# A change to a kernel

A Trainium2 kernel in Tile for eight cores. Each change is traced through the code before it is run; then its result is given, and at the end why.

## The inputs

From the reference program:

~~~python
D_MODEL = 2048
BATCH = 1
SEQ = 256
DEPTH = 2
N_META = 16
ATTN_HEADS = 16
ATTN_HEAD_DIM = 64
ATTN_WIDTH = ATTN_HEADS * ATTN_HEAD_DIM
Q_BLOCK = 128
CONV_WIDTH = D_MODEL - ATTN_WIDTH
CONV_K = 3
PROJ_WIDTH = 3 * ATTN_WIDTH + ATTN_HEADS + 3 * CONV_WIDTH
S5_GROUP = 16
S5_GROUPS = D_MODEL // S5_GROUP
S5_STATE = 64
S5_MIN_DECAY = 1e-4
S5_DT_MIN = 1e-3
S5_DT_MAX = 1e-1
FFN_HIDDEN = int(math.ceil(8 * D_MODEL / 3 / 256) * 256)
NORM_EPS = 1e-6
N_EVEN = (DEPTH + 1) // 2
N_ODD = DEPTH // 2
kernel_name = "fox_shortconv_s5_hybrid_trunk"
~~~

The reference program's inputs, by name, type and shape, before any split over the cores:

~~~text
x: bfloat16 [1, 256, 2048]
meta_tokens: bfloat16 [16, 2048]
norm_g: bfloat16 [2, 4, 2048]
ab_w_in: bfloat16 [1, 2048, 6160]
ab_b_f: bfloat16 [1, 16]
ab_conv_w: bfloat16 [1, 3, 1024]
ab_conv_b: bfloat16 [1, 1024]
ab_w_o: bfloat16 [1, 2048, 2048]
s5_a_re: bfloat16 [1, 128, 64]
s5_a_im: bfloat16 [1, 128, 64]
s5_log_step: bfloat16 [1, 128]
s5_b_re: bfloat16 [1, 128, 64, 16]
s5_b_im: bfloat16 [1, 128, 64, 16]
s5_c_re: bfloat16 [1, 128, 16, 64]
s5_c_im: bfloat16 [1, 128, 16, 64]
s5_d: bfloat16 [1, 2048]
s5_w_glu1: bfloat16 [1, 2048, 2048]
s5_w_glu2: bfloat16 [1, 2048, 2048]
ffn_w_gate: bfloat16 [2, 2048, 5632]
ffn_w_up: bfloat16 [2, 2048, 5632]
ffn_w_down: bfloat16 [2, 5632, 2048]
~~~

## The kernel

This version passes the check below. Parts that the changes do not touch are left out, as marked.

~~~python
import numpy as np
from concourse import mybir, bass
from concourse.masks import make_identity
AF = mybir.ActivationFunctionType
ALU = mybir.AluOpType
AX = mybir.AxisListType
BF = mybir.dt.bfloat16
F32 = mybir.dt.float32
AXES = ("core_a", "core_b", "hbm")
L = 272
LR = 256
NCH = 34
LNEXP = "natural_log_exp_and_others"
EPS = 1e-6
def input_shard_spec():
    ax = AXES
    return {
# ... lines 18 to 29 left out
        "s5_w_glu1": (None, None, ax),
        "s5_w_glu2": (None, None, ax),
        "ffn_w_gate": (None, None, ax),
        "ffn_w_up": (None, None, ax),
# ... lines 34 to 52 stand in the diff
    GROUP = [list(range(8))]
    out = outs[0]
    def tt(eng, o, a, b, op):
        return eng.tensor_tensor(out=o, in0=a, in1=b, op=op)
    def mul(eng, o, a, b):
        return tt(eng, o, a, b, ALU.mult)
    def add(eng, o, a, b):
        return tt(eng, o, a, b, ALU.add)
    def sub(eng, o, a, b):
        return tt(eng, o, a, b, ALU.subtract)
    def ts(eng, o, a, s1, op0, s2=None, op1=None):
        if op1 is None:
            return eng.tensor_scalar(out=o, in0=a, scalar1=s1, scalar2=None, op0=op0)
        return eng.tensor_scalar(out=o, in0=a, scalar1=s1, scalar2=s2, op0=op0, op1=op1)
    def stt(o, a, s, b, op0, op1):
        return V.scalar_tensor_tensor(out=o, in0=a, scalar=s, in1=b, op0=op0, op1=op1)
    def act(o, a, f, **kw):
        return S.activation(out=o, in_=a, func=f, **kw)
    import contextlib
    stack = contextlib.ExitStack()
    with stack:
        cp = stack.enter_context(tc.sbuf_pool(name="const", bufs=1))
        wp = stack.enter_context(tc.sbuf_pool(name="wts", bufs=1))
        dp = stack.enter_context(tc.sbuf_pool(name="wdp", bufs=1))
        hp = stack.enter_context(tc.sbuf_pool(name="hp", bufs=1))
        ap_ = stack.enter_context(tc.sbuf_pool(name="acts", bufs=1))
        def big(name, shape, dt=BF):
            return ap_.tile(shape, dt, name=name, tag="big", bufs=4)
        def f2(name, shape=None, dt=F32):
            return ap_.tile(shape or [128, 2, L], dt, name=name, tag="f2", bufs=5)
        def f1(name, shape=None, dt=F32):
            return ap_.tile(shape or [128, L], dt, name=name, tag="f1", bufs=14)
        def hb(name, shape=None, dt=BF):
            return ap_.tile(shape or [128, L], dt, name=name, tag="hb", bufs=8)
        def c1(name, shape, dt=F32):
            return ap_.tile(shape, dt, name=name, tag="c1", bufs=6)
        pp = stack.enter_context(tc.psum_pool(name="ps", bufs=1))
        def acc(name, dt=F32):
# ... lines 91 to 97 stand in the diff
        u0 = big("u0", [128, 16, L])
        xj = big("xj", [128, 2, 2048])
        xt = [x01[:, 0, :], x01[:, 1, :], xj[:, 0, :]]
# ... lines 101 to 119 stand in the diff
        colb = {"q": 0, "k": 1024, "v": 2048, "gc": 3072 + 16 + 1024, "xc": 3072 + 16 + 2048, "gb": 3072 + 16}
        slot = {"q": (0, 0), "k": (0, 1), "v": (1, 0), "gc": (1, 1), "xc": (2, 0), "gb": (2, 1)}
        def load_in(n):
# ... lines 123 to 133 stand in the diff
        SY.dma_start(out=cwc[:, 3:4], in_=ins["ab_conv_b"].rearrange("o c -> c o"))
# ... lines 135 to 141 stand in the diff
        SY.dma_start(out=s5ab[8:16, :], in_=ins["s5_a_im"][0].rearrange("(q r) p -> q (r p)", r=2))
        lsb = cp.tile([128, 8], BF, name="lsb")
        lsv = ins["s5_log_step"].rearrange("o (q r) -> r o q", r=2)
        for r in range(2):
            SY.dma_start(out=lsb[64 * r:64 * r + 64, :], in_=lsv[r].broadcast_to([64, 8]))
        bw = cp.tile([128, 2, 8, 16], BF, name="bw")
        for ri, n in enumerate(("s5_b_re", "s5_b_im")):
            bv = ins[n][0].rearrange("(q r) p h -> r p q h", r=2)
            for r in range(2):
                SY.dma_start(out=bw[64 * r:64 * r + 64, ri], in_=bv[r])
        cw_in = cp.tile([128, 2, 2, 64], BF, name="cw_in")
        for ri, n in enumerate(("s5_c_re", "s5_c_im")):
            SY.dma_start(out=cw_in[:, ri], in_=ins[n][0].rearrange("(t g) h p -> (g h) t p", t=2))
# ... lines 155 to 180 stand in the diff
        invd = cp.tile([8, 128], F32, name="invd")
        V.memset(invd[:], 1.0 / 2048.0)
        onesb = cp.tile([128, 1], BF, name="onesb")
# ... lines 184 to 188 left out
        epsc = cp.tile([128, 1], F32, name="epsc")
        V.memset(epsc[:], EPS)
        ones1 = f1("ones1", [2, L])
        V.memset(ones1[:], 1.0)
        hpi = cp.tile([128, 1], F32, name="hpi")
        V.memset(hpi[:], float(np.pi / 2))
# ... lines 195 to 241 stand in the diff
        ts(V, zf[:], zf[:], bfc[:], ALU.add)
        az = f1("az", [2, L])
        act(az[:], zf[:], AF.Abs)
        act(az[:], az[:], AF.Exp, scale=-1.0)
        act(az[:], az[:], AF.Ln, bias=1.0)
        mnz = f1("mnz", [2, L])
        ts(V, mnz[:], zf[:], 0.0, ALU.min)
# ... lines 249 to 312 stand in the diff
        stt(cv[:], zc[:, 2:L + 2], cwf[:, 2:3], cv[:], ALU.mult, ALU.add)
        mul(V, cv[:], cv[:], r0b[:])
# ... lines 315 to 328 stand in the diff
        agS = [ap_.tile([24, L], F32, name=f"agS{i}") for i in range(5)]
# ... lines 330 to 339 stand in the diff
            st = pp.tile([1, 512], F32, name=name, tag="ms", bufs=2)
            for i, s in enumerate(srcs):
                T.matmul(st[0:1, 0:n], lhsT=onesb[:], rhs=s, start=(i == 0), stop=(i == len(srcs) - 1))
            sb = f1("stsb", [1, L])
            V.tensor_copy(out=sb[0:1, 0:n], in_=st[0:1, 0:n])
            return sb
        def bcast_sum(ag, n, name):
            ps = pp.tile([128, 512], F32, name=name, tag="ms", bufs=2)
            T.matmul(ps[:, 0:n], lhsT=invd[:], rhs=ag[0:8, 0:n], start=True, stop=True)
            return ps
        def ag_send(cc, dst, src, sem, pat, **sizes):
            return cc.remote_dma_broadcast_einops(dst, src, remote_sem=sem, repeat=pat, sizes=sizes or None)
        def mixer_out(cc, sems, mps, n, base, agm, agsA, agsB, gi, base_u, hown, pre, extra=None):
# ... lines 353 to 358 left out
            i0 = ag_send(cc, agm[:, :, 0, 0:n], mgg[:, 0, 0:n], sems[0], "R p f -> S p R f")
            sb = colsum([msq[:, t, 0:n] for t in range(2)], n, pre + "cs")
            i1 = ag_send(cc, agsA[0:8, 0:n], sb[0:1, 0:n], sems[1], "R p f -> S (R p) f")
            i2 = ag_send(cc, agm[:, :, 1, 0:n], mgg[:, 1, 0:n], sems[2], "R p f -> S p R f")
            for t in range(2):
                act(mg[:, t, 0:n], mps[t], AF.Copy, scale=Go[:, 4 * gi + 1, t:t + 1])
            if extra:
# ... lines 366 to 383 stand in the diff
            add(V, h1[:, :, 0:n], h1[:, :, 0:n], hown)
            hsq = f1(pre + "hsq", [128, 2, L], BF)
            act(hsq[:, :, 0:n], h1[:, :, 0:n], AF.Square)
            sb2 = colsum([hsq[:, t, 0:n] for t in range(2)], n, pre + "cs2")
            i3 = ag_send(cc, agsB[0:8, 0:n], sb2[0:1, 0:n], sems[3], "R p f -> S (R p) f")
            cc.wait_inc(sems[3], i3, acquire=[agsB[0:8, 0:n]])
# ... lines 390 to 392 left out
            r2 = rstd_from(rp2[:, 0:n], n, "r2")
            return u2, h1, r2, shh
        KORD = [2 * r + t for t in range(2) for r in range(8)]
        def ffn_hidden(cc, sems, u2, r2, n, wgu, agH, pre, extra=None):
            incs = []
            S.preload_act_table_set("silu_and_others")
            def mm(ps, c0, k):
                T.matmul(ps[:, 0:n], lhsT=wgu[:, k, c0:c0 + 128], rhs=u2[:, k, 0:n], start=(k == 0), stop=(k == 15))
            def finish(t, gp, up):
                if t < 5:
                    m, ga, ua, rr = 128, gp[:, 0:n], up[:, 0:n], r2[:, 0:n]
                else:
                    m, ga, ua, rr = 64, gp[0:64, 0:n], gp[64:128, 0:n], r2[64:128, 0:n]
                g1 = f1("g1")
                u1 = f1("u1")
                mul(V, g1[:m, 0:n], ga, r2[:m, 0:n])
                act(g1[:m, 0:n], g1[:m, 0:n], AF.Silu)
                mul(V, u1[:m, 0:n], ua, rr)
                hd = hb("hd")
                mul(V, hd[:m, 0:n], g1[:m, 0:n], u1[:m, 0:n])
                if t < 5:
                    dst = agH[:, 8 * t:8 * t + 8, 0:n]
                    incs.append((ag_send(cc, dst, hd[:, 0:n], sems[t], "R p f -> S p R f"), dst))
                else:
                    dst = agH[:, 40:44, 0:n]
                    incs.append((ag_send(cc, dst, hd[:64, 0:n], sems[t], "R (a p) f -> S (R p) a f", a=4), dst))
            head = [(acc(pre + "g"), acc(pre + "u")) for _ in range(2)]
            for k in KORD:
                for t in range(2):
                    mm(head[t][0], 128 * t, k)
                    mm(head[t][1], 768 + 128 * t, k)
            for t in range(2):
                finish(t, *head[t])
            if extra:
                extra()
            for t in range(2, 6):
                gp = acc(pre + "g")
                up = acc(pre + "u") if t < 5 else None
                for k in KORD:
                    mm(gp, 128 * t, k)
                if t < 5:
# ... lines 434 to 443 stand in the diff
            ab = cp.tile([128, 2, 8], F32, name="ab")
            V.tensor_copy(out=ab[:].rearrange("p a b -> p (a b)"), in_=abp[:, 0:16])
            lam = t("lam")
            ts(V, lam[:], ab[:, 0], -1e-4, ALU.min)
            dl = t("dl")
            act(dl[:], lsb[:], AF.Exp)
            x1, ang = t("x1"), t("ang")
            mul(V, x1[:], lam[:], dl[:])
            mul(V, ang[:], ab[:, 1], dl[:])
            em, po, mk = t("em"), t("po"), t("mk")
            act(em[:], x1[:], AF.Exp)
            ts(V, em[:], em[:], -1.0, ALU.add)
            xs = t("xs")
            ts(V, xs[:], x1[:], -0.4, ALU.max)
            ts(V, po[:], xs[:], 1.0 / 8, ALU.mult, 1.0, ALU.add)
            for d in (7, 6, 5, 4, 3, 2):
                mul(V, po[:], po[:], xs[:])
                ts(V, po[:], po[:], 1.0 / d, ALU.mult, 1.0, ALU.add)
            mul(V, po[:], po[:], xs[:])
            ts(V, mk[:], x1[:], -0.35, ALU.is_ge)
            sub(V, po[:], po[:], em[:])
            mul(V, po[:], po[:], mk[:])
            add(V, em[:], em[:], po[:])
            mag = t("mag")
            ts(V, mag[:], em[:], 1.0, ALU.add)
            kq = t("kq")
            rg = t("rg")
            MAGIC = 12582912.0
            ts(V, kq[:], ang[:], float(1.0 / (2 * np.pi)), ALU.mult)
            ts(V, kq[:], kq[:], MAGIC, ALU.add)
            ts(V, kq[:], kq[:], -MAGIC, ALU.add)
            p1, p2 = 6.28125, 0.0019350051879882812
            p3 = float(2 * np.pi - p1 - p2)
            for c in (p1, p2, p3):
# ... lines 478 to 490 stand in the diff
            nr, ni = t("nr"), t("ni")
            mul(V, nr[:], em[:], cs[:])
            add(V, nr[:], nr[:], cm1[:])
            mul(V, ni[:], mag[:], sn[:])
# ... lines 495 to 508 left out
            bb = cp.tile([128, 2, 8, 16], F32, name="bb")
# ... lines 510 to 518 left out
            pw = cp.tile([128, 2, 9, 8], F32, name="pw")
# ... lines 520 to 548 left out
            RT = cp.tile([128, 2, 8, NCH], F32, name="RT")
# ... lines 550 to 560 left out
            MD = cp.tile([128, 2, 8, 33], F32, name="MD")
            V.tensor_copy(out=MD[:], in_=m8[:].unsqueeze(1).unsqueeze(3).to_broadcast([128, 2, 8, 33]))
            V.memset(MD[:, :, :, 0:1], 0.0)
            CT = cp.tile([128, 2, 8, 16], F32, name="CT")
            cps = msc("cps", BF)
            for ri in range(2):
                for tt_ in range(2):
                    T.transpose(cps[0:64, (ri * 2 + tt_) * 128:(ri * 2 + tt_ + 1) * 128], cw_in[:, ri, tt_, :], identb[:])
            cpv = cps[0:64, 0:512].rearrange("p (a q r h) -> p a q r h", a=2, q=8, r=2)
            for r in range(2):
# ... lines 571 to 579 stand in the diff
            def vh(a, r, n, h):
                return a[:, r, 4 * h:4 * h + 4].unsqueeze(1).to_broadcast([128, n, 4, 16])
            E = V
            bbp = cp.tile([128, 2, 8, 32], BF, name="bbp")
            for r in range(2):
                ts(E, bbp[:, :, :, 16 * r:16 * r + 16], bb[:], padm[:, r:r + 1], ALU.mult)
            for src, n, dst in ((bb, 8, WT), (CT, 9, GD)):
                for ri in range(2):
                    for h in range(2):
# ... lines 589 to 593 left out
                        if dst is WT:
                            wa, wb = [a[:, 0:n].rearrange("p n q h -> p (n q) h").unsqueeze(2).to_broadcast([128, 32, 2, 16]) for a in (ta, tb2)]
                            tt(E, WT[:, ri, h].rearrange("p n q r h -> p (n q) r h"), wa, wb, ALU.add if ri else ALU.subtract)
                        elif ri == 0:
# ... lines 598 to 606 stand in the diff
                for ri in range(2):
                    for dh in range(2):
                        wps = msc("wps", BF)
# ... lines 610 to 615 stand in the diff
                for qq in range(4):
                    q = tt_ * 4 + qq
                    for ri in range(2):
                        T.matmul(kps[32 * qq:32 * qq + 32, 0:128], lhsT=bbp[:, ri, q, :], rhs=GD[:, ri, 0:8, q, :],
                                 start=(ri == 0), stop=(ri == 1), tile_position=(0, 32 * qq))
                kv = kps[:, 0:128].rearrange("p (d h) -> p d h", d=8).unsqueeze(2).to_broadcast([128, 8, 8, 16])
                mv = maskg.unsqueeze(1).unsqueeze(3).to_broadcast([128, 8, 8, 16])
                mul(V, KB[:, tt_], kv, mv)
                k0 = KB[:, tt_, 0].rearrange("p a b -> p (a b)")
# ... lines 625 to 658 stand in the diff
                gv = ins[n][0].rearrange("(k p) c -> p k c", p=128)
                for h in range(2):
# ... lines 661 to 666 stand in the diff
                ts(V, fg[:, t, :], fp[t][:, 0:L], Go[:, 3, t:t + 1], ALU.mult)
                act(fsq[0][:, t, :], fp[t][:, 0:L], AF.Square)
                mul(V, fsq[1][:, t, :], fg[:, t, :], h1[:, t, :])
                act(fsq[2][:, t, :], fp[t][:, 0:L], AF.Square, scale=Go[:, 3, t:t + 1])
            st3 = pp.tile([3, 512], F32, name="st3", tag="ms", bufs=2)
# ... lines 672 to 679 left out
            cc.wait_inc(sm_[6], i3, acquire=[agS[2][:]])
# ... lines 681 to 693 left out
            add(V, h2[:], h2[:], h1[:])
            u6 = f1("u6", [128, 2, L], BF)
            for t in range(2):
                stt(u6[:, t, :], h2[:, t, :], Go[:, 4, t:t + 1], r6[:], ALU.mult, ALU.mult)
            h2g = f1("h2g", [128, 2, LR], BF)
            for t in range(2):
# ... lines 700 to 706 stand in the diff
        u6v = u6[:].rearrange("p t (c j) -> p t c j", j=8)
        spq = [acc(f"sq{i}") for i in range(4)]
        spv = [a[:, 0:136].rearrange("p (r t c) -> p r t c", r=2, t=2) for a in spq]
# ... lines 710 to 732 left out
        V.tensor_tensor_scan(out=fl(zz[:]), data0=fl(MD[:]), data1=fl(vv[:]), initial=0.0, op0=ALU.mult, op1=ALU.add)
# ... lines 734 to 740 left out
        for q in range(8):
            t_, qq = q // 4, q % 4
            for j in range(8):
                for ri in range(2):
                    T.matmul(ypv[t_][32 * qq:32 * qq + 32, :, j], lhsT=CW[:, ri, j, q, :], rhs=xs_[:, ri, q, :],
                             start=False, stop=(q % 4 == 3 and j == 7 and ri == 1), tile_position=(0, 32 * qq), skip_group_check=True)
        gl = f1("gl", [128, 2, LR], BF)
        for t in range(2):
            act(gl[:, t, :], yp[t][:, 16:L], AF.Gelu_apprx_tanh)
# ... lines 750 to 770 stand in the diff
        agH1 = hp.tile([128, 44, LR], BF, name="agH1", offset=0)
        with tc.collective(replica_groups=GROUP, shared_outs=[agH1[:]], sems=6) as cc:
            sm_ = cc.sems
            ffn_hidden(cc, sm_, u4, r4, LR, wgu1, agH1, "f1")
            h3b = f1("h3b", [128, 2, LR], BF)
# ... lines 776 to 788 left out
        with tc.collective(replica_groups=GROUP, shared_outs=[agA[:], agR[:], agF[:]], sems=3) as cc:
            sm_ = cc.sems
            i0 = ag_send(cc, agX, h3t[:], sm_[0], "R p t f -> S p t R f")
# ... lines 792 to 797 left out
            i1 = ag_send(cc, agF[:], ssf[:], sm_[1], "R p t -> S p R t")
            i2 = ag_send(cc, agO, fo[:], sm_[2], "R p t f -> S p t R f")
            cc.wait_inc(sm_[0], i0, acquire=[agR[:]])
            cc.wait_inc(sm_[1], i1, acquire=[agF[:]])
            cc.wait_inc(sm_[2], i2, acquire=[agA[:]])
            rsF = cp.tile([128, 2], F32, name="rsF")
            V.tensor_reduce(out=rsF[:], in_=agF[:].rearrange("p r t -> p t r"), axis=AX.X, op=ALU.add)
            act(rsF[:], rsF[:], AF.Ln, scale=1.0 / 2048.0, bias=epsc[:])
            act(rsF[:], rsF[:], AF.Exp, scale=-0.5)
            for t in range(2):
                ob = big(f"ob{t}", [128, 2048])
                for h in range(2):
                    stt(ob[:, 1024 * h:1024 * h + 1024].rearrange("p (r f) -> p r f", r=4), agO[:, t, 4 * h:4 * h + 4, :], rsF[:, t:t + 1],
                        agX[:, t, 4 * h:4 * h + 4, :], ALU.mult, ALU.add)
                    SY.dma_start(out=out[0, 128 * t:128 * t + 128, 1024 * h:1024 * h + 1024], in_=ob[:, 1024 * h:1024 * h + 1024])
~~~

## The check

Each version is built for the chip and then run in the instruction-level simulator with its race detector on. The run must end, and the outputs must be finite and agree with the reference within bounds. A version can fail by a data race, a semaphore race, a deadlock, NaN or inf, wrong values, a read of memory that it has not written, or a refusal by the build. The simulator fills memory that was never written with NaN and refuses most reads of bytes that still belong to an earlier tile. Tile gives a tile its slot at its first write; tiles of one tag take their slots in the order in which the code first writes them, while other ready work may be reordered; a deadlock over slots is found when the kernel is built.

## Change 1, to the kernel above

~~~diff
--- before.py
+++ after.py
@@ -34,19 +34,18 @@
         "ffn_w_down": (None, None, ax),
     }
 def _consts():
-    c = np.zeros((128, 128 + 128 + 8 + 2 + 384 + 128), np.float32)
+    c = np.zeros((128, 128 + 8 + 2 + 128), np.float32)
     p = np.arange(128)
-    c[:, 0:128] = np.eye(128)
-    c[:, 128:256] = np.where(p[None, :] <= p[:, None], 0.0, -1e30)
+    c[:, 0:128] = np.where(p[None, :] <= p[:, None], 0.0, -1e30)
     for g in range(8):
-        c[:, 256 + g] = (p // 16 == g)
+        c[:, 128 + g] = (p // 16 == g)
     for a in range(2):
-        c[:, 264 + a] = (p // 64 == a)
-    c[:, 650:778] = ((p[:, None] % 32) // 16 == p[None, :] // 64)
+        c[:, 136 + a] = (p // 64 == a)
+    c[:, 138:266] = ((p[:, None] % 32) // 16 == p[None, :] // 64)
+    e = np.zeros((24, 3, 128), np.float32)
     for i in range(3):
-        for r in range(8):
-            c[r * 3 + i, 266 + i * 128: 266 + (i + 1) * 128] = 1.0 / 2048.0
-    return c
+        e[i::3, i] = 1.0 / 2048.0
+    return c, e
 def kernel(tc, ins, outs):
     nc = tc.nc
     V, S, P, T, SY = nc.vector, nc.scalar, nc.gpsimd, nc.tensor, nc.sync
@@ -91,7 +90,7 @@
             return pp.tile([128, 512], dt, name=name, tag="acc", bufs=6)
         def msc(name, dt=F32):
             return pp.tile([128, 512 if dt == F32 else 1024], dt, name=name, tag="ms", bufs=2)
-        stack.enter_context(tc.manual_schedule(engines={mybir.EngineType.Activation}))
+        stack.enter_context(tc.manual_schedule())
         pid = nc.partition_id()
         x01 = big("x01", [128, 2, 2048])
         xT = big("xT", [128, 16, L])
@@ -101,19 +100,19 @@
         junk = xj[:, 1, :]
         x = ins["x"][0]
         glt = cp.tile([128, 128], BF, name="glt")
+        SY.dma_start(out=xt[2][0:16, :], in_=x[240:256, :])
         SY.dma_start(out=xt[0][0:16, :], in_=ins["meta_tokens"][:, :])
         SY.dma_start(out=xt[0][16:128, :], in_=x[0:112, :])
+        SY.dma_start(out=glt[:], in_=ins["norm_g"].rearrange("l n (k p) -> (l n k) p", p=128))
         SY.dma_start(out=xt[1][:, :], in_=x[112:240, :])
-        SY.dma_start(out=xt[2][0:16, :], in_=x[240:256, :])
-        SY.dma_start(out=glt[:], in_=ins["norm_g"].rearrange("l n (k p) -> (l n k) p", p=128))
-        carr = _consts()
+        carr, earr = _consts()
         ctab = nc.inline_tensor(carr)
+        etab = nc.inline_tensor(earr)
         cst = cp.tile([128, carr.shape[1]], F32, name="cst")
-        identf = cst[:, 0:128]
-        maskg = cst[:, 256:264]
-        padm = cst[:, 264:266]
-        maskw = cst[:, 650:778]
-        selst = cst[0:24, 266:650].rearrange("p (i m) -> p i m", i=3)
+        selst = cp.tile([24, 3, 128], F32, name="selst")
+        maskg = cst[:, 128:136]
+        padm = cst[:, 136:138]
+        maskw = cst[:, 138:266]
         wi = ins["ab_w_in"][0].rearrange("(k p) c -> p k c", p=128)
         wfg = cp.tile([128, 16, 2], BF, name="wfg")
         w8 = [dp.tile([128, 16, 256], BF, name=f"win{i}", offset=8192 * i) for i in range(3)]
@@ -123,11 +122,12 @@
             i, h = slot[n]
             SY.dma_start(out=w8[i][:, :, h * 128:(h + 1) * 128], in_=wi[:, :, bass.ds(pid * 128 + colb[n], 128)])
         load_in("q")
+        load_in("k")
         SY.dma_start(out=wfg[:], in_=wi[:, :, bass.ds(pid * 2 + 3072, 2)])
-        SY.dma_start(out=cst[:], in_=ctab[:, :])
         bfc = cp.tile([2, 1], BF, name="bfc")
         SY.dma_start(out=bfc[:], in_=ins["ab_b_f"].rearrange("o h -> h o"))
-        for n in ("k", "v", "gc", "xc"):
+        SY.dma_start(out=cst[:], in_=ctab[:, :])
+        for n in ("v", "gc", "xc"):
             load_in(n)
         cwc = cp.tile([128, 4], BF, name="cwc")
         SY.dma_start(out=cwc[:, 0:3], in_=ins["ab_conv_w"][0].rearrange("j c -> c j"))
@@ -135,7 +135,7 @@
         load_in("gb")
         wo = big("wo", [128, 16, 256])
         wov = ins["ab_w_o"][0].rearrange("(k p) c -> p k c", p=128)
-        for h in (1, 0):
+        for h in (0, 1):
             SY.dma_start(out=wo[:, 8 * h:8 * h + 8], in_=wov[:, 8 * h:8 * h + 8])
         s5ab = cp.tile([16, 128], BF, name="s5ab")
         SY.dma_start(out=s5ab[0:8, :], in_=ins["s5_a_re"][0].rearrange("(q r) p -> q (r p)", r=2))
@@ -155,26 +155,31 @@
         dcol = cp.tile([128, 2], BF, name="dcol")
         SY.dma_start(out=dcol[:], in_=ins["s5_d"][0].rearrange("(t p) -> p t", p=128))
         g13b = cp.tile([128, 256], BF, name="g13b")
-        SY.dma_start(out=g13b[:], in_=ins["norm_g"][1, 3:4, bass.ds(pid * 256, 256)].broadcast_to([128, 256]))
         def load_ffn(l):
             wgu = wp.tile([128, 16, 1408], BF, name=f"wgu{l}", tag="wgu")
             gv = ins["ffn_w_gate"][l].rearrange("(k p) c -> p k c", p=128)
             uv = ins["ffn_w_up"][l].rearrange("(k p) c -> p k c", p=128)
-            for k in range(0, 16, 4):
-                SY.dma_start(out=wgu[:, k:k + 4, 0:704], in_=gv[:, k:k + 4, :])
-                SY.dma_start(out=wgu[:, k:k + 4, 768:1408], in_=uv[:, k:k + 4, 0:640])
+            for c0, c1_ in ((0, 256), (256, 512), (512, 704)):
+                for k in range(0, 16, 8):
+                    SY.dma_start(out=wgu[:, k:k + 8, c0:c1_], in_=gv[:, k:k + 8, c0:c1_])
+                    ce = min(c1_, 640)
+                    SY.dma_start(out=wgu[:, k:k + 8, 768 + c0:768 + ce], in_=uv[:, k:k + 8, c0:ce])
             SY.dma_start(out=wgu[:, :, 704:768], in_=uv[:, :, 640:704])
             wd = dp.tile([128, 44, 256], BF, name=f"wd{l}", offset=0)
             dv = ins["ffn_w_down"][l].rearrange("(r c) n -> c r n", r=8)
             for t in range(5):
-                SY.dma_start(out=wd[:, 8 * t:8 * t + 8, :], in_=dv[128 * t:128 * t + 128])
+                for r in (0, 4):
+                    SY.dma_start(out=wd[:, 8 * t + r:8 * t + r + 4, :], in_=dv[128 * t:128 * t + 128, r:r + 4])
             for r in range(8):
                 SY.dma_start(out=wd[16 * r:16 * r + 16, 40:44, :],
                              in_=ins["ffn_w_down"][l, 704 * r + 640:704 * r + 704].rearrange("(a p) n -> p a n", a=4))
             return wgu, wd
         wgu0, wd0 = load_ffn(0)
+        SY.dma_start(out=selst[:], in_=etab[:, :, :])
         identb = cp.tile([128, 128], BF, name="identb")
         make_identity(nc, identb[:])
+        identf = cp.tile([128, 128], F32, name="identf")
+        P.tensor_copy(out=identf[:], in_=identb[:])
         onesf = cp.tile([128, 128], F32, name="onesf")
         V.memset(onesf[:], 1.0)
         maskb = cp.tile([128, 128], BF, name="maskb")
@@ -195,47 +200,58 @@
         S.preload_act_table_set(LNEXP)
         ssx = cp.tile([128, 3], F32, name="ssx")
         V.memset(ssx[:], 1.0)
+        act(junk[:16], xt[2][:16], AF.Square, accum_out=ssx[:16, 2:3])
         act(junk[:], xt[0][:], AF.Square, accum_out=ssx[:, 0:1])
+        act(junk[:], xt[1][:], AF.Square, accum_out=ssx[:, 1:2])
+        rcx = cp.tile([128, 3], F32, name="rcx")
+        act(rcx[:], ssx[:], AF.Ln, scale=1.0 / 2048.0, bias=epsc[:])
+        act(rcx[:], rcx[:], AF.Exp, scale=-0.5)
         G = cp.tile([128, 8, 16], F32, name="G")
         Go = cp.tile([128, 8, 2], F32, name="Go")
+        gps = msc("gps", BF)
+        T.transpose(gps[:, 0:128], glt[:], identb[:])
+        V.tensor_copy(out=G[:].rearrange("p a b -> p (a b)"), in_=gps[:, 0:128])
+        xg2 = big("xg2", [128, 16, L])
         for kk in range(0, 16, 2):
             tp = pp.tile([128, 2, L], BF, name="tp", tag="acc", bufs=6)
             for j in range(2):
                 k = kk + j
                 for i, n in ((0, 128), (1, 128), (2, 16)):
                     T.transpose(tp[:, j, i * 128:i * 128 + n], xt[i][:n, k * 128:(k + 1) * 128], identb[:n, :n])
-            if kk == 0:
-                gps = msc("gps", BF)
-                T.transpose(gps[:, 0:128], glt[:], identb[:])
-                V.tensor_copy(out=G[:].rearrange("p a b -> p (a b)"), in_=gps[:, 0:128])
-            if (kk // 2) % 2 == 0:
-                V.tensor_copy(out=xT[:, kk:kk + 2, :], in_=tp[:])
-            else:
-                S.copy(out=xT[:, kk:kk + 2, :], in_=tp[:])
-            for k in (kk, kk + 1):
-                ts(V, u0[:, k, :], xT[:, k, :], G[:, 0, k:k + 1], ALU.mult)
-        V.tensor_copy(out=Go[:], in_=G[:, :, bass.ds(pid * 2, 2)])
-        act(junk[:], xt[1][:], AF.Square, accum_out=ssx[:, 1:2])
-        act(junk[:16], xt[2][:16], AF.Square, accum_out=ssx[:16, 2:3])
-        rcx = cp.tile([128, 3], F32, name="rcx")
-        act(rcx[:], ssx[:], AF.Ln, scale=1.0 / 2048.0, bias=epsc[:])
-        act(rcx[:], rcx[:], AF.Exp, scale=-0.5)
-        r0p = msc("r0p")
-        for i, n in ((0, 128), (1, 128), (2, 16)):
-            dg = f1("dg", [128, 128])
-            ts(V, dg[:n, :n], cst[:n, 0:n], rcx[:n, i:i + 1], ALU.mult)
-            T.matmul(r0p[:, i * 128:i * 128 + n], lhsT=onesf[:n, :], rhs=dg[:n, :n], start=True, stop=True)
-        r0b = f1("r0b")
-        V.tensor_copy(out=r0b[:], in_=r0p[:, 0:L])
-        V.tensor_copy(out=maskb[:], in_=cst[:, 128:256])
-        sel = cp.tile([2, 2, 128], F32, name="sel")
-        for h in range(2):
-            V.tensor_copy(out=sel[:, h, :], in_=cst[0:2, h:h + 1].to_broadcast([2, 128]))
+            for j in range(2):
+                ts(V, u0[:, kk + j, :], tp[:, j, :], G[:, 0, kk + j:kk + j + 1], ALU.mult)
+            S.copy(out=xT[:, kk:kk + 2, :], in_=tp[:])
         def proj(w, c0, m, name):
             ps = acc(name)
             for k in range(16):
                 T.matmul(ps[:m, 0:L], lhsT=w[:, k, c0:c0 + m], rhs=u0[:, k, :], start=(k == 0), stop=(k == 15))
             return ps
+        def wsl(n):
+            i, h = slot[n]
+            return w8[i], h * 128
+        qT = hb("qT")
+        kT = hb("kT")
+        vT = hb("vT")
+        qps = proj(*wsl("q"), 128, "qps")
+        r0p = msc("r0p")
+        for i, n in ((0, 128), (1, 128), (2, 16)):
+            dg = f1("dg", [128, 128])
+            ts(V, dg[:n, :n], identf[:n, 0:n], rcx[:n, i:i + 1], ALU.mult)
+            T.matmul(r0p[:, i * 128:i * 128 + n], lhsT=onesf[:n, :], rhs=dg[:n, :n], start=True, stop=True)
+        r0b = f1("r0b")
+        V.tensor_copy(out=r0b[:], in_=r0p[:, 0:L])
+        stt(qT[:], qps[:, 0:L], 0.125, r0b[:], ALU.mult, ALU.mult)
+        V.tensor_copy(out=Go[:], in_=G[:, :, bass.ds(pid * 2, 2)])
+        r0s = f1("r0s")
+        mul(P, r0s[:], r0b[:], r0b[:])
+        for k in range(16):
+            ts(P, xg2[:, k, :], xT[:, k, :], G[:, 2, k:k + 1], ALU.mult)
+        ps = proj(*wsl("k"), 128, "kps")
+        mul(V, kT[:], ps[:, 0:L], r0b[:])
+        V.tensor_copy(out=maskb[:], in_=cst[:, 0:128])
+        sel = cp.tile([2, 2, 128], F32, name="sel")
+        for h in range(2):
+            V.tensor_copy(out=sel[:, h, :], in_=identf[0:2, h:h + 1].to_broadcast([2, 128]))
         fps = proj(wfg, 0, 2, "fps")
         zf = f1("zf", [2, L])
         mul(V, zf[:], fps[0:2, 0:L], r0b[0:2, :])
@@ -249,64 +265,83 @@
         sub(V, mnz[:], az[:], mnz[:])
         negc = f1("negc", [2, L])
         V.tensor_tensor_scan(out=negc[:], data0=ones1[:], data1=mnz[:], initial=0.0, op0=ALU.mult, op1=ALU.add)
-        def wsl(n):
-            i, h = slot[n]
-            return w8[i], h * 128
-        qT = hb("qT")
-        kT = hb("kT")
-        vT = hb("vT")
-        ps = proj(*wsl("q"), 128, "qps")
-        stt(qT[:], ps[:, 0:L], 0.125, r0b[:], ALU.mult, ALU.mult)
-        ps = proj(*wsl("k"), 128, "kps")
-        mul(V, kT[:], ps[:, 0:L], r0b[:])
-        ps = proj(*wsl("v"), 128, "vps")
-        mul(V, vT[:], ps[:, 0:L], r0b[:])
+        xown = f1("xown", [128, 2, L], BF)
+        gg = cp.tile([128, 2, 2], F32, name="gg")
+        mul(V, gg[:, 0, :], Go[:, 1, :], Go[:, 2, :])
+        mul(V, gg[:, 1, :], Go[:, 5, :], Go[:, 6, :])
+        QT = ((0, 128), (128, 128), (256, 16))
+        sps = [acc("sps0"), acc("sps1"), acc("sps2a"), acc("sps2b")]
+        def sview(qt, hh):
+            q0, qn = QT[qt]
+            kn = q0 + qn
+            return sps[2 + hh][:qn, 0:kn] if qt == 2 else sps[qt][:qn, hh * kn:(hh + 1) * kn]
+        for qt, (q0, qn) in enumerate(QT):
+            kn = q0 + qn
+            for hh in range(2):
+                b0 = 64 * hh
+                sv = sview(qt, hh)
+                T.matmul(sv, lhsT=qT[b0:b0 + 64, q0:kn], rhs=kT[b0:b0 + 64, 0:kn], start=True, stop=False)
+                T.matmul(sv, lhsT=sel[:, hh, 0:qn], rhs=negc[:, 0:kn], start=False, stop=False)
+                T.matmul(sv[:, q0:kn], lhsT=identb[:qn, :qn], rhs=maskb[:qn, :qn], start=False, stop=True)
+        vps = proj(*wsl("v"), 128, "vps")
+        pes = []
+        for qt, (q0, qn) in enumerate(QT):
+            kn = q0 + qn
+            nm = c1("nm", [128, 2])
+            sm = c1("sm", [128, 2])
+            pe = ap_.tile([128, 2, L], BF, name=f"pe{qt}", tag="f1", bufs=14)
+            if qt < 2:
+                V.tensor_reduce(out=nm[:qn], in_=sps[qt][:qn, 0:2 * kn].rearrange("p (h k) -> p h k", h=2), axis=AX.X, op=ALU.max, negate=True)
+            else:
+                for hh in range(2):
+                    V.tensor_reduce(out=nm[:qn, hh:hh + 1], in_=sview(2, hh), axis=AX.X, op=ALU.max, negate=True)
+            for hh in range(2):
+                act(pe[:qn, hh, :kn], sview(qt, hh), AF.Exp, bias=nm[:qn, hh:hh + 1], accum_out=sm[:qn, hh:hh + 1])
+            pes.append((pe, sm))
+        mul(V, vT[:], vps[:, 0:L], r0b[:])
         vtp = msc("vtp", BF)
         for i, n in ((0, 128), (1, 128), (2, 16)):
             T.transpose(vtp[:n, i * 128:(i + 1) * 128], vT[:, i * 128:i * 128 + n], identb[:])
         vtok = ap_.tile([128, 3, 128], BF, name="vtok")
-        V.tensor_copy(out=vtok[:, 0:2, :].rearrange("p a b -> p (a b)"), in_=vtp[:, 0:256])
-        V.tensor_copy(out=vtok[0:16, 2, :], in_=vtp[0:16, 256:384])
-        QT = ((0, 128), (128, 128), (256, 16))
+        S.copy(out=vtok[:, 0:2, :].rearrange("p a b -> p (a b)"), in_=vtp[:, 0:256])
+        S.copy(out=vtok[0:16, 2, :], in_=vtp[0:16, 256:384])
+        for pe, sm in pes:
+            qn = QT[pes.index((pe, sm))][1]
+            kn = sum(QT[pes.index((pe, sm))])
+            V.reciprocal(out=sm[:qn], in_=sm[:qn])
+            for hh in range(2):
+                ts(V, pe[:qn, hh, :kn], pe[:qn, hh, :kn], sm[:qn, hh:hh + 1], ALU.mult)
+        pT = ap_.tile([128, 2, 3, L], BF, name="pT", tag="big", bufs=4)
+        for qt, (q0, qn) in enumerate(QT):
+            kn = q0 + qn
+            pe = pes[qt][0]
+            tps = msc("tps", BF)
+            tv = tps[:, 0:2 * (qt + 1) * qn].rearrange("p (h b q) -> p h b q", h=2, b=qt + 1)
+            for hh in range(2):
+                for kb in range(qt + 1):
+                    kbn = min(128, kn - kb * 128)
+                    T.transpose(tv[:kbn, hh, kb, :], pe[:qn, hh, kb * 128:kb * 128 + kbn], identb[:qn, :qn])
+            nb = min(qt + 1, 2)
+            V.tensor_copy(out=pT[:, :, 0:nb, q0:kn], in_=tv[:, :, 0:nb, :])
+            if qt == 2:
+                V.tensor_copy(out=pT[:16, :, 2, q0:kn], in_=tv[:16, :, 2, :])
         oT = hb("oT")
+        ops = acc("ops")
         for hh in range(2):
             b0 = 64 * hh
-            pT = f2(f"pT{hh}", [128, 3, L], BF)
-            for qt, (q0, qn) in enumerate(QT):
-                kn = q0 + qn
-                sps = acc("sps")
-                T.matmul(sps[:qn, :kn], lhsT=qT[b0:b0 + 64, q0:kn], rhs=kT[b0:b0 + 64, 0:kn], start=True, stop=False)
-                T.matmul(sps[:qn, :kn], lhsT=sel[:, hh, 0:qn], rhs=negc[:, 0:kn], start=False, stop=False)
-                T.matmul(sps[:qn, q0:kn], lhsT=identb[:qn, :qn], rhs=maskb[:qn, :qn], start=False, stop=True)
-                nm = c1("nm", [128, 1])
-                V.tensor_reduce(out=nm[:qn], in_=sps[:qn, :kn], axis=AX.X, op=ALU.max, negate=True)
-                pe = hb("pe")
-                sm = c1("sm", [128, 1])
-                act(pe[:qn, :kn], sps[:qn, :kn], AF.Exp, bias=nm[:qn], accum_out=sm[:qn])
-                V.reciprocal(out=sm[:qn], in_=sm[:qn])
-                ts(V, pe[:qn, :kn], pe[:qn, :kn], sm[:qn], ALU.mult)
-                tps = msc("tps", BF)
-                for kb in range(qt + 1):
-                    kbn = min(128, kn - kb * 128)
-                    T.transpose(tps[:kbn, kb * 128:kb * 128 + qn], pe[:qn, kb * 128:kb * 128 + kbn], identb[:qn, :qn])
-                for kb in range(qt + 1):
-                    kbn = min(128, kn - kb * 128)
-                    V.tensor_copy(out=pT[:kbn, kb, q0:kn], in_=tps[:kbn, kb * 128:kb * 128 + qn])
-            ops = acc("ops")
             for kb, (k0, kbn) in enumerate(QT):
-                T.matmul(ops[b0:b0 + 64, k0:L], lhsT=vtok[:kbn, kb, b0:b0 + 64], rhs=pT[:kbn, kb, k0:L],
-                         start=(kb == 0), stop=(kb == 2))
-            V.tensor_copy(out=oT[b0:b0 + 64, :], in_=ops[b0:b0 + 64, 0:L])
+                T.matmul(ops[b0:b0 + 64, k0:L], lhsT=vtok[:kbn, kb, b0:b0 + 64], rhs=pT[:kbn, hh, kb, k0:L],
+                         start=(kb == 0), stop=(kb == 2), skip_group_check=True)
         gcs = f1("gcs")
         zc = f1("zc", [128, L + 2])
-        V.memset(zc[:, 0:2], 0.0)
+        P.memset(zc[:, 0:2], 0.0)
+        cwf = cp.tile([128, 4], F32, name="cwf")
+        P.tensor_copy(out=cwf[:], in_=cwc[:])
         ps = proj(*wsl("gc"), 128, "gcps")
-        mul(V, gcs[:], ps[:, 0:L], r0b[:])
-        mul(V, gcs[:], gcs[:], r0b[:])
+        V.tensor_copy(out=oT[:], in_=ops[:, 0:L])
+        mul(V, gcs[:], ps[:, 0:L], r0s[:])
         ps = proj(*wsl("xc"), 128, "xcps")
         mul(V, zc[:, 2:], ps[:, 0:L], gcs[:])
-        cwf = cp.tile([128, 4], F32, name="cwf")
-        V.tensor_copy(out=cwf[:], in_=cwc[:])
         cv = f1("cv")
         ts(V, cv[:], zc[:, 0:L], cwf[:, 0:1], ALU.mult, cwf[:, 3:4], ALU.add)
         stt(cv[:], zc[:, 1:L + 1], cwf[:, 1:2], cv[:], ALU.mult, ALU.add)
@@ -315,14 +350,6 @@
         ps = proj(*wsl("gb"), 128, "gbps")
         cT = hb("cT")
         mul(V, cT[:], ps[:, 0:L], cv[:])
-        xg2 = big("xg2", [128, 16, L])
-        for k in range(16):
-            ts(V, xg2[:, k, :], xT[:, k, :], G[:, 2, k:k + 1], ALU.mult)
-        xown = f1("xown", [128, 2, L], BF)
-        V.tensor_copy(out=xown[:], in_=xT[:, bass.ds(pid * 2, 2), :])
-        gg = cp.tile([128, 2, 2], F32, name="gg")
-        mul(V, gg[:, 0, :], Go[:, 1, :], Go[:, 2, :])
-        mul(V, gg[:, 1, :], Go[:, 5, :], Go[:, 6, :])
         agA = ap_.tile([128, 16, L], BF, name="agA")
         agM = ap_.tile([128, 8, 2, L], BF, name="agM")
         agH0 = hp.tile([128, 44, L], BF, name="agH0", offset=0)
@@ -330,10 +357,12 @@
         agF = ap_.tile([128, 8, 2], F32, name="agF")
         def fl3(a):
             return a.rearrange("p a b c -> p a (b c)")
-        def rstd_from(ps_ap, n, name, dt=F32):
+        def rstd_from(ps_ap, n, name, hcopy=None):
             r = f1(name)
             ln = f1("ln")
             act(ln[:, 0:n], ps_ap, AF.Ln, bias=epsc[:])
+            if hcopy is not None:
+                act(hcopy[:, 0:n], ln[:, 0:n], AF.Exp, scale=-0.5)
             act(r[:, 0:n], ln[:, 0:n], AF.Exp, scale=-0.5)
             return r
         def colsum(srcs, n, name):
@@ -366,18 +395,16 @@
                 extra()
             cc.wait_inc(sems[1], i1, acquire=[agsA[0:8, 0:n]])
             rp = bcast_sum(agsA, n, pre + "rp")
-            r1 = rstd_from(rp[:, 0:n], n, "r1")
             r1h = hb(pre + "r1h")
-            V.tensor_copy(out=r1h[:, 0:n], in_=r1[:, 0:n])
+            r1 = rstd_from(rp[:, 0:n], n, "r1", r1h)
             cc.wait_inc(sems[0], i0, acquire=[agm[:, :, 0, 0:n]])
             cc.wait_inc(sems[2], i2, acquire=[agm[:, :, 1, 0:n]])
             u2 = big(pre + "u2", [128, 16, L])
             u2v = u2[:, :, 0:n].rearrange("p (r t) f -> p r t f", t=2)
-            for t in range(2):
-                for r in range(0, 8, 4):
-                    rb = r1h[:, 0:n].unsqueeze(1).to_broadcast([128, 4, n])
-                    mul(V, u2v[:, r:r + 4, t, :], agm[:, r:r + 4, t, 0:n], rb)
-                    add(V, u2v[:, r:r + 4, t, :], u2v[:, r:r + 4, t, :], base_u(r, t))
+            for t, ra, re in ((0, 0, 2), (0, 2, 5), (0, 5, 8), (1, 0, 4), (1, 4, 8)):
+                rb = r1h[:, 0:n].unsqueeze(1).to_broadcast([128, re - ra, n])
+                mul(V, u2v[:, ra:re, t, :], agm[:, ra:re, t, 0:n], rb)
+                add(V, u2v[:, ra:re, t, :], u2v[:, ra:re, t, :], base_u(ra, re, t))
             h1 = f2(pre + "h1")
             rb = r1[:, 0:n].unsqueeze(1).to_broadcast([128, 2, n])
             mul(V, h1[:, :, 0:n], mg[:, :, 0:n], rb)
@@ -434,10 +461,12 @@
                     for k in KORD:
                         mm(up, 768 + 128 * t, k)
                 finish(t, gp, up)
+                if extra:
+                    extra()
             S.preload_act_table_set(LNEXP)
             for t, (i, d) in enumerate(incs):
                 cc.wait_inc(sems[t], i, acquire=[d])
-        def s5_small_a():
+        def s5_small():
             t = lambda n: cp.tile([128, 8], F32, name=n)
             abp = msc("abp", BF)
             T.transpose(abp[:, 0:16], s5ab[:], identb[0:16, 0:16])
@@ -478,13 +507,13 @@
                 ts(V, rg[:], kq[:], -c, ALU.mult)
                 add(V, ang[:], ang[:], rg[:])
             ts(V, ang[:], ang[:], 3.1415925, ALU.min, -3.1415925, ALU.max)
-            return t, ab, lam, em, mag, ang
-        def s5_small_b(t, ab, lam, em, mag, ang):
             sn, cs, sh = t("sn"), t("cs"), t("sh")
+            S.preload_act_table_set("silu_and_others")
             act(sn[:], ang[:], AF.Sin)
             act(sh[:], ang[:], AF.Sin, scale=0.5)
             act(cs[:], ang[:], AF.Abs)
             act(cs[:], cs[:], AF.Sin, scale=-1.0, bias=hpi[:])
+            S.preload_act_table_set(LNEXP)
             cm1 = t("cm1")
             mul(V, cm1[:], sh[:], sh[:])
             ts(V, cm1[:], cm1[:], -2.0, ALU.mult)
@@ -571,9 +600,8 @@
                 for ri in range(2):
                     V.tensor_copy(out=CT[64 * r:64 * r + 64, ri], in_=cpv[:, ri, :, r, :])
             return bb, pw, CT, RT, MD
-        def s5_big(bb, pw, CT):
+        def s5_big(bb, pw, CT, res):
             WT = big("WT", [128, 2, 2, 8, 4, 2, 16])
-            CW = big("CW", [128, 2, 8, 8, 32])
             GD = ap_.tile([128, 2, 9, 8, 16], BF, name="GD")
             def pwh(r, n, h):
                 return pw[:, r, 0:n, 4 * h:4 * h + 4].unsqueeze(3).to_broadcast([128, n, 4, 16])
@@ -598,9 +626,12 @@
                             sub(E, dst[:, ri, :, hs, :], ta[:, 0:n], tb2[:, 0:n])
                         else:
                             stt(fl3(dst[:, ri, :, hs, :]), fl3(ta[:, 0:n]), -1.0, fl3(tb2[:, 0:n]), ALU.mult, ALU.subtract)
+                        yield
+            CW = big("CW", [128, 2, 8, 8, 32])
             for ri in range(2):
                 for r in range(2):
                     ts(E, CW[:, ri, :, :, 16 * r:16 * r + 16], GD[:, ri, 1:9], padm[:, r:r + 1], ALU.mult)
+                yield
             WTT = big("WTT", [128, 2, 2, 8, 128])
             mw = maskw.unsqueeze(1).to_broadcast([128, 4, 128])
             for tt_ in range(2):
@@ -610,6 +641,7 @@
                         for d in range(4):
                             T.transpose(wps[:, d * 128:(d + 1) * 128], WT[:, ri, tt_, 4 * dh + d].rearrange("p q r h -> p (q r h)"), identb[:])
                         mul(V, WTT[:, tt_, ri, 4 * dh:4 * dh + 4], wps[:, 0:512].rearrange("p (a b) -> p a b", a=4), mw)
+                        yield
             KB = ap_.tile([128, 2, 8, 8, 16], BF, name="KB")
             for tt_ in range(2):
                 kps = msc("kps2")
@@ -625,34 +657,45 @@
                 dcf = c1("dcf", [128, 1])
                 V.tensor_copy(out=dcf[:], in_=dcol[:, tt_:tt_ + 1])
                 stt(k0, identf, dcf[:], k0, ALU.mult, ALU.add)
-            return CW, WTT, KB
-        s5box = []
+                yield
+            res.extend((CW, WTT, KB))
         outsA = [agA[:], agM[:], agS[0][:], agS[1][:]]
         with tc.collective(replica_groups=GROUP, shared_outs=outsA, sems=6) as cc:
             sm_ = cc.sems
+            i1 = ag_send(cc, agA[:, 0:8, :], oT[:], sm_[1], "R p f -> S p R f")
             i0 = ag_send(cc, agA[:, 8:16, :], cT[:], sm_[0], "R p f -> S p R f")
-            i1 = ag_send(cc, agA[:, 0:8, :], oT[:], sm_[1], "R p f -> S p R f")
-            cc.wait_inc(sm_[0], i0, acquire=[agA[:, 8:16, :]])
+            bb, pw, CT, RT, MD = s5_small()
+            V.tensor_copy(out=xown[:], in_=xT[:, bass.ds(pid * 2, 2), :])
+            s5res = []
+            gen = s5_big(bb, pw, CT, s5res)
+            def step(n=1):
+                for _ in range(n):
+                    next(gen, None)
             cc.wait_inc(sm_[1], i1, acquire=[agA[:, 0:8, :]])
             mp = [acc(f"mp{t}") for t in range(2)]
-            for j, k in enumerate(list(range(8, 16)) + list(range(8))):
+            for k in range(8):
                 for t in range(2):
-                    T.matmul(mp[t][:, 0:L], lhsT=wo[:, k, 128 * t:128 * t + 128], rhs=agA[:, k, :], start=(j == 0), stop=(j == 15))
-            def base0(r, t):
-                return xg2[:].rearrange("p (r t) f -> p r t f", t=2)[:, r:r + 4, t, :]
+                    T.matmul(mp[t][:, 0:L], lhsT=wo[:, k, 128 * t:128 * t + 128], rhs=agA[:, k, :], start=(k == 0), stop=False)
+            cc.wait_inc(sm_[0], i0, acquire=[agA[:, 8:16, :]])
+            for t in range(2):
+                for k in range(8, 16):
+                    T.matmul(mp[t][:, 0:L], lhsT=wo[:, k, 128 * t:128 * t + 128], rhs=agA[:, k, :], start=False, stop=(k == 15))
+            def base0(ra, re, t):
+                return xg2[:].rearrange("p (r t) f -> p r t f", t=2)[:, ra:re, t, :]
             u2, h1, r2, shh = mixer_out(cc, sm_[2:6], [mp[t][:, 0:L] for t in range(2)], L, None, agM, agS[0], agS[1], 0, base0, xown[:], "a",
-                                    lambda: s5box.append(s5_small_a()))
+                                    lambda: step(2))
         with tc.collective(replica_groups=GROUP, shared_outs=[agH0[:], agS[2][:]], sems=7) as cc:
             sm_ = cc.sems
-            def tables():
-                bb, pw, CT, RT, MD = s5_small_b(*s5box[0])
-                s5box.append((RT, MD) + tuple(s5_big(bb, pw, CT)))
-            ffn_hidden(cc, sm_[0:6], u2, r2, L, wgu0, agH0, "f0", tables)
-            RT, MD, CW, WTT, KB = s5box[1]
+            ffn_hidden(cc, sm_[0:6], u2, r2, L, wgu0, agH0, "f0", step)
             fp = [acc(f"fp{t}") for t in range(2)]
             for k in range(44):
                 for t in range(2):
                     T.matmul(fp[t][:, 0:L], lhsT=wd0[:, k, 128 * t:128 * t + 128], rhs=agH0[:, k, :], start=(k == 0), stop=(k == 43))
+                if k % 3 == 2:
+                    step()
+            for _ in gen:
+                pass
+            CW, WTT, KB = s5res
             glu = []
             for n in ("s5_w_glu1", "s5_w_glu2"):
                 w = hp.tile([128, 16, 256], BF, name=n, offset=8192 * len(glu))
@@ -661,6 +704,7 @@
                     SY.dma_start(out=w[:, 8 * h:8 * h + 8], in_=gv[:, 8 * h:8 * h + 8])
                 glu.append(w)
             wgu1, wd1 = load_ffn(1)
+            SY.dma_start(out=g13b[:], in_=ins["norm_g"][1, 3:4, bass.ds(pid * 256, 256)].broadcast_to([128, 256]))
             fg = f2("fg")
             fsq = [f1(f"fsq{i}", [128, 2, L], BF) for i in range(3)]
             for t in range(2):
@@ -700,7 +744,7 @@
                 ts(V, h2g[:, t, :], h2[:, t, 16:], Go[:, 6, t:t + 1], ALU.mult)
         agR = big("agR", [128, 8, 2, LR])
         outsB = [agR[:], agA[:], agM[:], agS[3][:], agS[4][:]]
-        cc_ctx = tc.collective(replica_groups=GROUP, shared_outs=outsB, sems=6)
+        cc_ctx = tc.collective(replica_groups=GROUP, shared_outs=outsB, sems=7)
         cc = cc_ctx.__enter__()
         i4 = ag_send(cc, agR[:], h2g[:], cc.sems[5], "R p t f -> S p R t f")
         S.preload_act_table_set("gelu_apprx_tanh_and_others")
@@ -750,21 +794,27 @@
         S.preload_act_table_set(LNEXP)
         agG = agA[:, :, 0:LR].rearrange("p (r t) f -> p r t f", t=2)
         sm_ = cc.sems
-        i0 = ag_send(cc, agG, gl[:], sm_[0], "R p t f -> S p R t f")
-        cc.wait_inc(sm_[0], i0, acquire=[agA[:]])
+        i0 = ag_send(cc, agG[:, :, 0, :], gl[:, 0, :], sm_[0], "R p f -> S p R f")
+        i5 = ag_send(cc, agG[:, :, 1, :], gl[:, 1, :], sm_[6], "R p f -> S p R f")
+        cc.wait_inc(sm_[0], i0, acquire=[agG[:, :, 0, :]])
         zp = [[acc(f"zp{w}{t}") for t in range(2)] for w in range(2)]
         m1 = f2("m1", [128, 2, LR])
+        for k in KORD[:8]:
+            for t in range(2):
+                for w in range(2):
+                    T.matmul(zp[w][t][:, 0:LR], lhsT=glu[w][:, k, 128 * t:128 * t + 128], rhs=agA[:, k, 0:LR], start=(k == 0), stop=False)
+        cc.wait_inc(sm_[6], i5, acquire=[agG[:, :, 1, :]])
         for t in range(2):
             for w in (1, 0):
-                for k in range(16):
-                    T.matmul(zp[w][t][:, 0:LR], lhsT=glu[w][:, k, 128 * t:128 * t + 128], rhs=agA[:, k, 0:LR], start=(k == 0), stop=(k == 15))
+                for k in KORD[8:]:
+                    T.matmul(zp[w][t][:, 0:LR], lhsT=glu[w][:, k, 128 * t:128 * t + 128], rhs=agA[:, k, 0:LR], start=False, stop=(k == 15))
             sg = f1("sg", [128, LR])
             act(sg[:], zp[1][t][:, 0:LR], AF.Exp, scale=-1.0)
             ts(V, sg[:], sg[:], 1.0, ALU.add)
             V.reciprocal(out=sg[:], in_=sg[:])
             mul(V, m1[:, t, :], zp[0][t][:, 0:LR], sg[:])
-        def base1(r, t):
-            return agR[:, r:r + 4, t, :]
+        def base1(ra, re, t):
+            return agR[:, ra:re, t, :]
         cc.wait_inc(sm_[5], i4, acquire=[agR[:]])
         u4, h3, r4, _ = mixer_out(cc, sm_[1:5], [m1[:, t, :] for t in range(2)], LR, None, agM, agS[3], agS[4], 1, base1, h2[:, :, 16:], "b")
         cc_ctx.__exit__(None, None, None)
~~~

### Trace

1. The hunks, in order.
- `_consts` returns `c` of 266 columns and `e` of shape (24, 3, 128). The identity leaves the table.
- `tc.manual_schedule()` loses its `engines={...Activation}` argument.
- The first DMAs are reordered. `selst` becomes its own tile, and `maskg`, `padm`, `maskw` get new columns.
- `load_in("k")` moves up, and `cst` loads after `bfc`. The `wo` halves swap order.
- `g13b` loads later. The `load_ffn` pieces are recut. `identf` is made on Pool.
- The transpose loop evacuates `tp` (tag `acc`, 6) twice: V to `u0`, S to `xT`. `xg2` moves to Pool, `r0s` is new.
- Attention uses four live score tiles, `pe` in tag `f1`, and one `pT` `[128, 2, 3, L]` in tag `big`, bufs 4.
- `rstd_from` writes the bf16 copy. `base_u` takes (ra, re, t).
- `s5_small` merges two parts; `s5_big` becomes a generator advanced by `step`.
- The gather of `oT` goes first. The gather of `gl` is split over `sm_[0]` and `sm_[6]`, with sems=7.

2. Constants. Column ranges are 0:128 mask, 128:136 `maskg`, 136:138 `padm`, 138:266 `maskw`, in total 128+8+2+128 = 266. `e[i::3, i]` sets rows i, i+3, ..., i+21, the former `r * 3 + i`. `maskb` reads `cst[:, 0:128]`, now the mask. `sel` and `dg` read `identf`, written by `P.tensor_copy(out=identf[:], in_=identb[:])` earlier in the code. The values carry over.

3. `load_ffn` columns. For gate, 0:256, 256:512 and 512:704 cover 704. For up, `ce = min(c1_, 640)` gives 768:1024, 1024:1280 and 1280:1408, and the remaining 64 go to 704:768 as before. `wd` is cut in r = 0 and 4, covering 8 rows per t. All bytes are written.

4. Tag `big`, start of the kernel. `return ap_.tile(shape, dt, name=name, tag="big", bufs=4)` gives four slots. First writes in code order: `xj` (`xt[2][0:16, :]` by DMA), `x01` (`xt[0][0:16, :]`), `wo` (`SY.dma_start(out=wo[:, 8 * h:8 * h + 8], ...)`), then `u0` (`ts(V, u0[:, kk + j, :], tp[:, j, :], ...)` at kk=0), then `xT` (`S.copy(out=xT[:, kk:kk + 2, :], in_=tp[:])` at kk=0). `u0` takes slot 4. `xT` is fifth and needs a release. `xg2`, though created above the loop, is first written by Pool afterwards.

5. Which of the first four can be released before `xT` is written? `wo` is read in the first collective by the matmuls with `lhsT=wo[...]`. `u0` is read by every `proj`. `x01` and `xj` are read by three Square activations, which precede the copies on S, and by the transposes of `xt[i][:n, k * 128:(k + 1) * 128]` for k = 0 to 15. So the earliest release follows the transposes of kk = 14.

6. Can those transposes all run? Each trip takes a `tp` of tag `acc`, bufs 6, and there are eight trips. kk = 0, 2, 4, 6, 8, 10 fill the six slots. kk = 12 needs the first `tp` released, and its readers are the two `ts` into `u0` and the `S.copy` into `xT`. The `ts` can run; the copy waits for the slot of `xT`. That slot waits for the transposes at kk = 12 and 14, which wait for the copy. The circle closes.

7. Did the version before have this? There the order was `x01`, `xj`, `wo`, `xT`, `u0`. `tp` was read only by the copies into `xT`, which held the fourth slot, and `u0` was made from `xT`. The `ts` into `u0` could wait for `x01` while V, then outside the manual schedule, went on with the copies. The change makes `tp` depend on both tiles, so whichever comes fifth blocks it. The swap of order alone would not matter.

8. A check of the assumption about `wo`: suppose its slot were given after `u0` and `xT`. Then the loop would run, `x01` and `xj` would free two slots, and the next question is `pT`. It is `ap_.tile([128, 2, 3, L], BF, name="pT", tag="big", bufs=4)`, first written at `V.tensor_copy(out=pT[:, :, 0:nb, q0:kn], ...)`. By then `wo` and `xg2` have been first written earlier in the code. The live tiles are `wo` (read by the first collective's matmuls), `xg2` (read by `base0`), `xT` (read by `V.tensor_copy(out=xown[:], in_=xT[:, bass.ds(pid * 2, 2), :])` in that collective) and `u0` (read by `proj(*wsl("gc"), ...)`, `xc`, `gb`).

9. Could `u0` come free first? If every engine keeps code order, as dropping the `engines` argument indicates, the gc projection follows the `ops` matmuls on TensorE, and these read `pT`. So `u0` waits for `pT`. Even if TensorE work were reordered, `xT` and `xg2` serve later readers, and only `u0` could give way. With code order, four of four slots are held, and `pT` has none. This is a second circle, independent of where `wo` falls among the first tiles.

10. Remaining places. `sps` holds four `acc` slots, `vps` a fifth and `ops` a sixth, within 6. In `sps[qt]` of qt=1, both heads lie in 2·256 fp32 = 512, one bank; the second head's start clears bits after the first group has finished, which the Trainium skill's PSUM page allows, since clearing touches bits and not data. `ops` writes heads to partitions 0-63 and 64-127, different quadrants.

11. Of the Pool operands, `r0s` from `r0b`, `xg2` from `xT` and `G`, `cwf` from `cwc` all lie in SBUF; the Trainium skill's PSUM page forbids GpSimd only PSUM. The split gather of `gl` uses k = 2r for `sm_[0]` and k = 2r+1 for `sm_[6]`; `KORD[:8]` is the even k, starting at k = 0, and `KORD[8:]` ends at 15. Starts and stops agree, and index 6 fits sems=7.

12. Generator: `for _ in gen` drains it, so `res.extend` runs before `CW, WTT, KB = s5res`. Nothing undefined.

13. Weighing. Steps 4 to 6 give a circle between the slot of `xT` and the six `acc` slots, and steps 8 and 9 give another over `pT`. Neither depends on timing, and slots are settled at the build. The forecast is a deadlock over slots, met first at `S.copy(out=xT...)` against the seventh `tp`. The main doubt is whether the builder orders `wo` differently and frees a tile not seen here.

Verdict before the run: it deadlocks (chance of passing: 9 in 100).

### Result

The version deadlocked.

~~~text
concourse.bass_interp.DeadlockException: Deadlock detected!
Tile tp_306 (needed by I-307, InstMatmult from kernel.py::220) is waiting for a slot of tag 'acc' of pool 'ps' (bufs=6); all of that tag's slots are held by tp_246, tp_256, tp_266, tp_276, tp_286, tp_296.
Tile xT_122 (needed by I-255, InstTensorCopy from kernel.py::223) is waiting for a slot of tag 'big' of pool 'acts' (bufs=4); all of that tag's slots are held by u0_123, wo_152, x01_121, xj_124.
Tile wd0_186 (needed by I-187, InstDMACopy from kernel.py::172) is waiting for a slot of tag 'offset=0 bytes=22528 bufs=1 align_bytes=32' of pool 'wdp' (bufs=1); live tiles on the bytes of that tag's free slots: win0_136, win1_137, win2_138.
If the tiles on a line above must be live at the same time, raise bufs= for their tag or give some of them another tag.
If tiles on the same bytes must be live at the same time, give one of them other bytes, for example with offset= or a larger ring window.
Core 0, ins I-188, InstDMACopy from kernel.py::172 deadlocked waiting for instruction I-187, InstDMACopy from kernel.py::172 to start in instruction I-188
Core 0, ins I-189, InstDMACopy from kernel.py::172 deadlocked waiting for instruction I-188, InstDMACopy from kernel.py::172 to start in instruction I-189
Core 0, ins I-197, InstDMACopy from kernel.py::174 deadlocked waiting for instruction I-196, InstDMACopy from kernels/tile_own_4
~~~

## Trying a fix

Steps 4 to 6 found it: `xT_122` waits behind `u0_123`, `wo_152`, `x01_121`, `xj_124`, while `tp_306` is the seventh `tp`. Step 9 adds `pT`. Moving `wo` to `hp` bytes, idle until `agH0` arrives, removes one live tile from both circles; the `wd0_186` line merely follows.

~~~diff
--- before.py
+++ after.py
@@ -134,5 +134,5 @@
         SY.dma_start(out=cwc[:, 3:4], in_=ins["ab_conv_b"].rearrange("o c -> c o"))
         load_in("gb")
-        wo = big("wo", [128, 16, 256])
+        wo = hp.tile([128, 16, 256], BF, name="wo", offset=0)
         wov = ins["ab_w_o"][0].rearrange("(k p) c -> p k c", p=128)
         for h in (0, 1):
~~~

With `wo` gone, `xj`, `x01`, `u0` and `xT` fill the four `big` slots; `xg2` and `pT` then follow the two inputs. The 8192 bytes lie inside the range of `agH0`, so no space is added, and `agH0` waits for the last matmul on `wo`, as `agH1` does for the GLU weights. The risk is a second fault hidden so far: the two score groups in one bank, the other tags, or left-out lines. Chance of passing: 68 in 100.

The patched version failed with a data race.

~~~text
concourse.bass_interp.WorkerRaceCondition: Worker process crashed during simulation: 1 (exit code 1), 2 (exit code 1), 3 (exit code 1), 4 (exit code 1), 5 (exit code 1), 6 (exit code 1), 7 (exit code 1), 8 (exit code 1)
Worker 1 raised bass_rust.PsumBankConflict: PSUM bank conflict (core 0): PE WRITE(sps0_433) and the earlier PE WRITE(sps0_433) both use PSUM bank 3, partitions 0-31, and nothing orders them: the earlier instruction is PE instruction #199 and engine PE is only synchronized with PE instructions through #197. PSUM collision: two Tensor Engine matmuls from different row tiles (stationary operands at SBUF partitions 0 and 64, tiling mode 64x128) write the same PSUM bank quadrant (partitions 0-127 and 0-127) without ordering. The PE array runs different row tiles of one tiling mode concurrently; on  [cut]
[cut]
~~~

### A second try, on top of the first

The slot deadlock is gone; a fault it hid shows. The message, cut at its end, names two PE writes of `sps0_433` in bank 3, from row tiles 0 and 64 in mode 64x128, unordered. In blocks 0 and 1 `sview` puts both heads of a block in one bank: `lhsT=qT[b0:b0 + 64, q0:kn]` starts at partition 0, then 64. Before the change each head took its own `acc("sps")`. `sps1` has the same slip; `ops` does not, its operands start at partition 0. A repair must give each head its own banks within four tiles. Grouping by head does it: blocks 0 and 1 take columns 0:128 and 128:384, and block 2 keeps its tiles. The joint reduction over two heads must then run per head.

~~~diff
--- before.py
+++ after.py
@@ -275,5 +275,5 @@
             q0, qn = QT[qt]
             kn = q0 + qn
-            return sps[2 + hh][:qn, 0:kn] if qt == 2 else sps[qt][:qn, hh * kn:(hh + 1) * kn]
+            return sps[2 + hh][:qn, 0:kn] if qt == 2 else sps[hh][:qn, q0:q0 + kn]
         for qt, (q0, qn) in enumerate(QT):
             kn = q0 + qn
@@ -291,9 +291,6 @@
             sm = c1("sm", [128, 2])
             pe = ap_.tile([128, 2, L], BF, name=f"pe{qt}", tag="f1", bufs=14)
-            if qt < 2:
-                V.tensor_reduce(out=nm[:qn], in_=sps[qt][:qn, 0:2 * kn].rearrange("p (h k) -> p h k", h=2), axis=AX.X, op=ALU.max, negate=True)
-            else:
-                for hh in range(2):
-                    V.tensor_reduce(out=nm[:qn, hh:hh + 1], in_=sview(2, hh), axis=AX.X, op=ALU.max, negate=True)
+            for hh in range(2):
+                V.tensor_reduce(out=nm[:qn, hh:hh + 1], in_=sview(qt, hh), axis=AX.X, op=ALU.max, negate=True)
             for hh in range(2):
                 act(pe[:qn, hh, :kn], sview(qt, hh), AF.Exp, bias=nm[:qn, hh:hh + 1], accum_out=sm[:qn, hh:hh + 1])
~~~

Every score bank now receives 64-row matmuls from one row tile only. The tile count stays four, and 128 + 256 = 384 columns fit the 512 of a bank. Block 0 closes all its columns before block 1 starts, and that start clears bits, not data. The new risk is a complaint about two groups in one bank; later collectives have also not yet been reached by a run, so a third fault may remain. Chance of passing: 77 in 100.

The patched version passed the check.

The run confirms both repairs together in the simulator; the patched version was not run on a chip. The patch cures both faults. It gives up the change's joint reduction over two heads in blocks 0 and 1, and the shared bytes make `agH0` wait for the last use of `wo`. Separate banks are one repair for the second fault, though the second try says that a repair must give them: ordering the two heads' matmuls would also satisfy the rule. No run tested the `sview` line apart from the new reductions. The printed lines show no further place to mend.

## Why change 1 failed

Two rules decide the case. By the check's text a tile takes its slot at its first write, so a fifth tile of a four-slot tag waits for a release. Before the change `tp` fed only `xT`, the fourth first write, and `u0` was made from `xT`.

The second rule is on the Trainium skill's PSUM page: matmuls from different row tiles of one tiling mode may not write one bank and quadrant at the same time, and software has to order them. Queue order does not supply this. The heads' score operands start 64 partitions apart, and before the change each head and block had an `acc` tile of its own.

On a chip. The build stops while the instructions are being ordered, so no program exists and nothing reaches a chip.

The trace in hindsight. The forecast was right. Steps 4 to 6 decided it, and they hold. The result settles step 13's doubt about `wo`. Step 9 rests on a reading of what dropping `engines` does, and step 7 on V's freedom to reorder in the earlier kernel. The second circle of steps 8 and 9, over `pT`, was never met by itself: the build stopped at the first, and moving `wo` out of the tag opened both.

Step 10 looked at the accumulation bits and the bank's size where two heads share a score bank, but not at the row tiles of their operands. The first try's run showed that fault, which the deadlock had hidden; the patched version gives each head its own banks.

To carry over. When a PSUM tile in a loop gains a second reader that writes another tile of a full SBUF tag, list that tag's first writes in code order and check that each tile beyond the tag's `bufs` can get a released slot before the loop uses up its PSUM slots. When matmul outputs are packed into one bank, compare the start partitions of their operands as well as their columns: outputs in the same quadrant that come from different row tiles of one tiling mode need something beyond queue order between them, or separate banks.
